# A change to a kernel

A Trainium2 kernel in Tile. Each change is traced through the code before it is run; then its result is given, and at the end why.

## The inputs

From the reference program:

~~~python
D_MODEL = 1024
BATCH = 1
SEQ = 256
DEPTH = 1
MEM_LEN = 256
D_MIX = D_MODEL
SSD_DIM = D_MIX // 2
SSD_HEAD_DIM = 64
SSD_HEADS = SSD_DIM // SSD_HEAD_DIM
SSD_GROUPS = 2
SSD_STATE = 64
CONV_K = 4
CHUNK = 128
SB_DIM = D_MIX - SSD_DIM
SB_HEAD_DIM = 64
SB_HEADS = SB_DIM // SB_HEAD_DIM
Q_BLOCK = 128
XA_HEADS = 4
XA_HEAD_DIM = 128
XA_DIM = XA_HEADS * XA_HEAD_DIM
D_FF = 4 * D_MODEL
EPS = 1e-5
GN = SSD_GROUPS * SSD_STATE
CONV_DIM = SSD_DIM + 2 * GN
IN_DIM = SSD_DIM + CONV_DIM + SSD_HEADS + 3 * SB_DIM
DEPTH_2 = 2
N_MIXERS = 2
N_CONV_LAYERS = (DEPTH_2 + N_MIXERS - 1) // N_MIXERS
N_NSA_LAYERS = DEPTH_2 // N_MIXERS
CONV_WIDTH = 31
N_HEADS = 16
HEAD_DIM = 64
N_KV = 4
GROUP = N_HEADS // N_KV
ROT_DIM = HEAD_DIM // 4
ROPE_THETA = 500000.0
CMP_LEN = 32
CMP_STRIDE = 16
CMP_HIDDEN = 256
SEL_LEN = 64
SEL_TOPK = 16
WINDOW = 512
D_FF_2 = 2816
FFN_CONV_WIDTH = 3
EPS_2 = 1e-6
PROJ_SIZES = (N_HEADS * HEAD_DIM,) + (N_KV * HEAD_DIM,) * 6 + (3 * N_HEADS,)
def setup_inputs(seed=0):
    out = dict(first_inputs(seed))
    for name, value in second_inputs(seed + 1).items():
        if name != "x":
            out[name + "_2"] = value
    return out
def setup_inputs(seed=0):
    import zlib
    import numpy as np
    out = dict(_drawn_inputs(seed))
    spreads = {}
    factors = {'conv_b': 3.416,
     'ssd_norm_g': 4.237,
     'sb_norm_g': 4.076,
     'norm_xa_g': 8.0,
     'norm_mem_g': 8.0,
     'norm_ff_g': 3.09,
     'conv_b_pw1_2': 3.88,
     'conv_ln_b_2': 4.075,
     'nsa_q_norm_2': 8.0,
     'nsa_kc_norm_2': 8.0,
     'nsa_ks_norm_2': 8.0,
     'nsa_kw_norm_2': 8.0,
     'nsa_pe_k_2': 8.0,
     'ffn_b_dw_2': 4.377}
    for name, (base, spread) in spreads.items():
        noise = np.random.default_rng([zlib.crc32(name.encode()), seed]).standard_normal(out[name].shape)
        drawn = base * np.exp(spread * noise) if base else spread * noise
        out[name] = __import__('jax').numpy.asarray(drawn.astype(out[name].dtype))
    for name, factor in factors.items():
        out[name] = (out[name] * factor).astype(out[name].dtype)
    return out
~~~

## The kernel

This version passes the check below. Parts that the changes do not touch are left out, as marked.

~~~python
import math
from contextlib import ExitStack
import numpy as np
import concourse.bass as bass
import concourse.tile as tile
from concourse import mybir
from concourse._compat import with_exitstack
F32 = mybir.dt.float32
F32R = mybir.dt.float32r
BF = mybir.dt.bfloat16
AF = mybir.ActivationFunctionType
ALU = mybir.AluOpType
AX = mybir.AxisListType
P = 128
T = 256
D = 1024
ND = 8
NF1 = 32
NF2 = 22
EPS1 = 1e-5
EPS2 = 1e-6
NEG = -1e30
NC4 = 7
NT2 = 6
NT1 = 8
PW_ORDER = (0, 1, 2, 4, 3, 6, 5, 7)
PW_PE = {2: 31, 3: 31, 5: 31, 7: 24}
def _up(w, c0=0, c1=None, cols=None):
    s = w[:, c0:c1] if cols is None else w[:, cols]
    k, n = s.shape
    return s.reshape(k // P, P, n).transpose(1, 0, 2).reshape(P, -1)
def _down(w, k, rows=None):
    return w[k * P:(k + 1) * P] if rows is None else w[rows]
def _pair_heads(i):
    gp, r = divmod(i, 4)
    return (2 * gp) * 4 + r, (2 * gp + 1) * 4 + r
def _pair_cols(i):
    e, o = _pair_heads(i)
    return list(range(64 * e, 64 * e + 64)) + list(range(64 * o, 64 * o + 64))
def _plan():
    p = []
    def add(key, width, f):
        p.append((key, width, f))
    def ups(key, name, c0, n, lay=0):
        for j in range(n):
            add((key, j), 1024, lambda I, j=j: _up(I[name][lay], c0 + P * j, c0 + P * j + P))
    def rows(key, name, c0, n):
        for j in range(2 * n):
            c, k = c0 + 256 * (j // 2), 512 * (j % 2)
            add((key, j), 1024, lambda I, c=c, k=k: _up(I[name][0][k:k + 512], c, c + 256))
    def downs(key, name, ks, lay=0):
        for j in ks:
            add((key, j), 1024, lambda I, j=j: _down(I[name][lay], j))
# ... lines 54 to 70 left out
    downs("ff2", "w_ff2", (NF1 - 2, NF1 - 1))
    def both(key, name, lay, j, n):
        ups2 = ((key, 2 * j), P * j), ((key, 2 * j + 1), n + P * j)
        for k, c in ups2:
            add(k, 1024, lambda I, c=c: _up(I[name][lay], c, c + P))
    def ffn(lay):
        for j in range(NF2 // 2):
            for i in (2 * j, 2 * j + 1):
                both("up%d" % lay, "ffn_w_up_2", lay, i, NF2 * P)
            if j:
                downs("dn%d" % lay, "ffn_w_down_2", (2 * j - 2, 2 * j - 1), lay)
        downs("dn%d" % lay, "ffn_w_down_2", (NF2 - 2, NF2 - 1), lay)
# ... lines 83 to 85 left out
    ffn(0)
    def nin(j, key):
        ups(key, "nsa_w_in_2", 1024 + 256 * j, 2)
    def ncm(key, name):
        for j in range(4):
            add((key, j), 1024, lambda I, j=j: _up(I[name][0][512 * j:512 * j + 512]))
    nin(0, "nkc"), nin(2, "nks"), rows("nvs", "nsa_w_in_2", 1792, 1), ncm("ck", "nsa_ck_w1_2")
    nin(1, "nvc"), nin(4, "nkw"), rows("nvw", "nsa_w_in_2", 2304, 1)
# ... lines 94 to 101 left out
_PLAN = _plan()
def _col(v, n):
    return np.ascontiguousarray(np.asarray(v).reshape(n, P).T)
def _taps(w, n):
    k = w.shape[0]
    return w.T.reshape(n, P, k).transpose(1, 0, 2).reshape(P, n * k)
def _top(v, n):
    out = np.zeros((P, n), v.dtype)
    out[:v.shape[0]] = v.reshape(-1, n)
    return out
def _pe(v):
    return v.reshape(16, 2, 64).transpose(1, 2, 0).reshape(P, 16)
def _w2(w):
    return w.reshape(2, P, 64).transpose(1, 0, 2)
_VECS = [
# ... lines 117 to 138 left out
    ("g_q", 1, lambda I: _col(np.tile(I["nsa_q_norm_2"].reshape(64), 2), 1)),
    ("g_kc", 1, lambda I: _col(np.tile(I["nsa_kc_norm_2"].reshape(64), 2), 1)),
    ("g_ks", 1, lambda I: _col(np.tile(I["nsa_ks_norm_2"].reshape(64), 2), 1)),
    ("g_kw", 1, lambda I: _col(np.tile(I["nsa_kw_norm_2"].reshape(64), 2), 1)),
# ... lines 143 to 147 left out
    ("b_dw1", 22, lambda I: _col(I["ffn_b_dw_2"][1], 22)),
    ("ck_w2", 256, lambda I: np.concatenate([_w2(I["nsa_ck_w2_2"][0])] * 2, axis=2).reshape(P, 256)),
    ("cv_w2", 128, lambda I: _w2(I["nsa_cv_w2_2"][0]).reshape(P, 128)),
]
def _offsets(items):
    o, out = 0, {}
    for name, n, *_ in items:
        out[name] = (o, n)
        o += n
    return out, o
_VOFF, _VN = _offsets(_VECS)
_CONS = [("ident", P), ("ones", P), ("eps", 4), ("strict", P), ("tri", P), ("negtri", P), ("negone", P), ("sbmask", P),
         ("blk", P), ("rot", P), ("cos", T), ("sin", T), ("cmask", P), ("cmpadd", 64), ("cmpmul", 64)]
_COFF, _CN = _offsets(_CONS)
def _constants():
    i = np.arange(P)[:, None]
    j = np.arange(P)[None, :]
    c = {}
    c["ident"] = i == j
    c["ones"] = np.ones((P, P))
    c["eps"] = np.broadcast_to(np.array([EPS1, EPS2, 1.0, EPS1 * EPS2]), (P, 4))
    c["strict"] = i > j
    c["tri"] = i <= j
    c["negtri"] = -1.0 * (i >= j)
    c["negone"] = -np.ones((P, P))
    c["sbmask"] = np.where(i < j, 0.0, NEG)
    c["blk"] = np.where(i // 64 == j // 64, 1.0 / 64, 0.0)
    rot = np.zeros((P, P))
    for b in (0, 64):
        for d in range(8):
            rot[b + d + 8, b + d] = -1.0
            rot[b + d, b + d + 8] = 1.0
    c["rot"] = rot
    inv = np.float32(500000.0) ** (-np.arange(8, dtype=np.float32) * np.float32(2.0 / 16))
    ang = np.arange(T, dtype=np.float32)[None, :] * inv[:, None]
    cos, sin = np.ones((P, T), np.float32), np.zeros((P, T), np.float32)
    for b in (0, 64):
        for d in range(16):
            cos[b + d] = np.cos(ang[d % 8])
            sin[b + d] = np.sin(ang[d % 8])
    c["cos"], c["sin"] = cos, sin
    c["cmask"] = np.where(j <= i, 0.0, NEG)
    n = np.arange(32)[None, None, :]
    q = np.arange(P)[:, None, None] + P * np.arange(2)[None, :, None]
    ok = (n < 15) & (16 * n + 31 <= q)
    c["cmpadd"] = np.where(ok, 0.0, NEG).reshape(P, 64)
    c["cmpmul"] = ok.astype(np.float32).reshape(P, 64)
    return np.concatenate([np.asarray(c[n], np.float32) for n, _ in _CONS], axis=1)
class W:
    def __init__(self, hi, lo):
        self.h, self.l = hi, lo
@with_exitstack
def kernel_body(ctx: ExitStack, tc: tile.TileContext, x: bass.AP, mem: bass.AP, stream: bass.AP,
                           vecs: bass.AP, cons: bass.AP, out: bass.AP, upto=None):
    nc = tc.nc
    cpool = ctx.enter_context(tc.tile_pool(name="cpool", bufs=1))
    wpool = ctx.enter_context(tc.tile_pool(name="wpool", bufs=1))
    apool = ctx.enter_context(tc.tile_pool(name="apool", bufs=1))
    spool = ctx.enter_context(tc.tile_pool(name="spool", bufs=2))
    psum = ctx.enter_context(tc.tile_pool(name="psum", bufs=1, space=bass.MemoryType.PSUM))
    act, dve, pool, pe = nc.scalar, nc.vector, nc.gpsimd, nc.tensor
    def acc_bank(shape, name):
        return psum.tile(shape, F32, tag="acc", name=name, bufs=4)
    def up_bank(shape, name):
        return psum.tile(shape, F32, tag="up", name=name, bufs=2)
    def ms_bank(shape, name):
        return psum.tile(shape, F32, tag="ms", name=name, bufs=2)
    def mm(ps, l, r, start, stop, **kw):
        pe.matmul(ps, l, r, start=start, stop=stop, skip_group_check=True, **kw)
    ct = cpool.tile([P, _CN], F32, name="ct")
    vt = cpool.tile([P, _VN], F32, name="vt")
    first = _COFF["strict"][0]
    nc.sync.dma_start(ct[:, :first], cons[:, :first])
    nc.sync.dma_start(vt[:, :16], vecs[:, :16])
    def load_tokens(src, eng):
        v = src.rearrange("o (t p) d -> p (o t) d", p=P)
        ts = []
        for j in range(4):
            t = spool.tile([P, 2, 256], F32, tag="t2", name="xin", bufs=NT2)
            eng.dma_start(t, v[:, :, 256 * j:256 * j + 256])
            ts.append(t)
        return ts
    mem_in = load_tokens(mem, nc.sync)
    def con(name):
        o, n = _COFF[name]
        return ct[:, o:o + n]
    def vec(name, j=0, n=1):
        o = _VOFF[name][0]
        return vt[:, o + j:o + j + n]
    ident, ones = con("ident"), con("ones")
    eps1, eps2, one, eps12 = (con("eps")[:, i:i + 1] for i in range(4))
    offs, o = {}, 0
    for key, width, _ in _PLAN:
        offs[key] = (o, width)
        o += P * width
    def chunk(key, n):
        off, width = offs[key]
        raw = wpool.tile([P, 1024], F32, tag="raw", name="raw", bufs=5)
        nc.sync.dma_start(raw[:, :width], stream[off:off + P * width].rearrange("(p c) -> p c", p=P))
        hi = wpool.tile([P, 1024], F32R, tag="hi", name="hi", bufs=7)
        lo = wpool.tile([P, 1024], F32R, tag="lo", name="lo", bufs=7)
        act.activation(hi[:, :width], raw[:, :width], AF.Copy)
        dve.tensor_sub(lo[:, :width], raw[:, :width], hi[:, :width].bitcast(F32))
        return W(hi[:, :width].rearrange("p (k n) -> p k n", n=n), lo[:, :width].rearrange("p (k n) -> p k n", n=n))
    def mm_b(ps, w, kt, c, xs, kx, start, stop):
        mm(ps, w.h[:, kt, c], xs.h[:, kx, :], start, False)
        mm(ps, w.h[:, kt, c], xs.l[:, kx, :], False, False)
        mm(ps, w.l[:, kt, c], xs.h[:, kx, :], False, stop)
    def mm_a(ps, xs, kx, t, w, kt, c, start, stop):
        mm(ps, xs.h[:, kx, t], w.h[:, kt, c], start, False)
        mm(ps, xs.h[:, kx, t], w.l[:, kt, c], False, False)
        mm(ps, xs.l[:, kx, t], w.h[:, kt, c], False, stop)
    def up_pair(key, j, xs, mid=None):
        ps = up_bank([P, 2, T], "ps_" + key)
        for i in range(2):
            if i and mid:
                mid()
            w = chunk((key, 2 * j + i), P)
            for kt in range(ND):
                mm_b(ps[:, i, :], w, kt, slice(None), xs, kt, kt == 0 and i == 0, kt == ND - 1)
        return ps
    tables = {"set": None, "load": None, "users": []}
    LNEXP, SILU, SIGMOID = "natural_log_exp_and_others", "silu_and_others", "sigmoid_and_others"
    def after(a, b):
        tc.add_manual_dep(a.ins, b.ins.name, mybir.DependencyInfo(mybir.DependencyClass.NoSync,
                                                                  mybir.DependencyReason.DATA), reason="table")
    def fn(dst, src, func, **kw):
        name = {AF.Silu: SILU, AF.Sigmoid: SIGMOID}.get(func, LNEXP)
        if tables["set"] != name:
            load = act.preload_act_table_set(name)
            for i in tables["users"]:
                after(load, i)
            tables.update(set=name, load=load, users=[])
        i = act.activation(dst, src, func, **kw)
        after(i, tables["load"])
        tables["users"].append(i)
    class Acc:
        def __init__(self, name):
            self.b = [acc_bank([P, 2, T], name + str(i)) for i in range(4)]
            self.first = True
        def part(self, b, ws, xs, kx, last):
            for i in range(2):
                o = 2 * b + i
                for kt in range(2):
                    mm_b(self.b[b][:, i, :], ws[kt], 0, slice(P * o, P * o + P), xs, kx + kt,
                         self.first and not last and kt == 0 and i == 0, last and kt == 1)
        def add(self, key, xs, kx, ws=None):
            ws = ws or [chunk((key[0], key[1] + kt), D) for kt in range(2)]
            for b in range(4):
                self.part(b, ws, xs, kx, False)
            self.first = False
        def last(self, key, xa, ka, xb, kb):
            ws = [chunk((key[0], key[1] + kt), D) for kt in range(4)]
            for b, k in ((0, 0), (1, 0), (2, 0), (0, 1), (3, 0), (1, 1), (2, 1), (3, 1)):
                self.part(b, ws[2 * k:2 * k + 2], (xa, xb)[k], (ka, kb)[k], k == 1)
    def split(xs, sl, src, wide=True):
        act.activation(xs.h[sl], src, AF.Copy)
        dve.tensor_sub(xs.l[sl], src, xs.h[sl].bitcast(F32))
    def pair_tile(name, n=ND, bufs=1, tag=None):
        return W(apool.tile([P, n, T], F32R, tag=(tag or name) + "h", name=name + "h", bufs=bufs),
                 apool.tile([P, n, T], F32R, tag=(tag or name) + "l", name=name + "l", bufs=bufs))
    def u_tile():
        t = apool.tile([P, 2, 2, T], F32R, tag="c4", name="us", bufs=NC4)
        return W(t[:, 0], t[:, 1])
    def rs_of(ss, n, eps, name, rows=P):
        r = spool.tile([P, T], F32, tag="rs", name=name, bufs=3)
        fn(r[:rows], ss[:rows], AF.Ln, bias=eps[:rows], scale=1.0 / n)
        fn(r[:rows], r[:rows], AF.Exp, scale=-0.5)
        return r
    def rt(r):
        return r.row() if isinstance(r, Norm) else r
    def rb(r, n=2):
        return rt(r)[:, None, :].to_broadcast([P, n, T])
    sums = {}
    def squares(p, h2, lane=0, gain=None):
        sq = spool.tile([P, 2, T], F32, tag=("sq0", "xpad")[lane], name="sq", bufs=2)
        if gain is None:
            act.activation(sq, h2, AF.Square)
        else:
            for i in range(2):
                act.activation(sq[:, i, :], h2[:, i, :], AF.Square, scale=vec(gain, 2 * p + i))
        if p:
            pool.tensor_add(sq, sq, sums[lane])
        if p == 3:
            pool.tensor_add(sq[:, 0, :], sq[:, 0, :], sq[:, 1, :])
        sums[lane] = sq
        return sq[:, 0, :]
    class Norm:
        def __init__(self, gain, eps, name="x", n=ND):
            self.xs = pair_tile("x", bufs=2)
            self.gain, self.eps, self.n, self.rs = gain, eps, n, None
        def feed(self, p, h2):
            for i in range(2):
                g = vec(self.gain, 2 * p + i)
                s = (slice(None), 2 * p + i)
                act.activation(self.xs.h[s], h2[:, i, :], AF.Copy, scale=g)
                dve.scalar_tensor_tensor(self.xs.l[s], h2[:, i, :], g, self.xs.h[s].bitcast(F32),
                                         op0=ALU.mult, op1=ALU.subtract)
            self.sq = squares(p, h2)
        def row(self):
            if self.rs is None:
                ss = ms_bank([P, T], "ss_x")
                mm(ss, ones, self.sq, True, True)
                self.rs = rs_of(ss, P * self.n, self.eps, "rs")
            return self.rs
    def tok_col(row):
        row = rt(row)
        ps = ms_bank([P, 2], "ps_col")
        for t in range(2):
            mm(ps[:, t:t + 1], row[0:1, P * t:P * t + P], ones[0:1, 0:1], t == 0, True)
        c = spool.tile([P, 2], F32, tag="col", name="col", bufs=2)
        dve.tensor_copy(c, ps)
        return c
    def v_proj(key, n, xs, col, v):
        for j in range(n):
            ps = up_bank([P, 2, 256], "ps_v")
            for hf in range(2):
                w = chunk((key, 2 * j + hf), 256)
                for t in range(2):
                    for kt in range(4):
                        mm_a(ps[:, t, :], xs, 4 * hf + kt, slice(P * t, P * t + P), w, kt, slice(None),
                             hf == 0 and kt == 0 and t == 0, hf == 1 and kt == 3)
            if isinstance(col, Norm):
                col = tok_col(col)
            for t in range(2):
                act.activation(v[:, t, 256 * j:256 * j + 256], ps[:, t, :], AF.Copy, scale=col[:, t:t + 1])
        return v
    def new_h(name="hT"):
        return apool.tile([P, ND, T], F32, tag="hT", name=name)
    def dump(h):
        for t in range(2):
            for q in range(4):
                ps = ms_bank([P, 256], "ps_t")
                for i in range(2):
                    pe.transpose(ps[:, P * i:P * i + P], h[:, 2 * q + i, P * t:P * t + P], ident)
                ot = spool.tile([P, 256], F32, tag="t2", name="ot", bufs=NT2)
                act.activation(ot, ps, AF.Copy)
                nc.sync.dma_start(out[0, P * t:P * t + P, 256 * q:256 * q + 256], ot)
    def turned(t_):
        ps = ms_bank([P, 2, T], "ps_t")
        for f in range(2):
            for t in range(2):
                pe.transpose(ps[:, f, P * t:P * t + P], t_[:, t, P * f:P * f + P], ident)
        return ps
    mn = Norm("g_mem", eps1, "mem")
    for j in range(4):
        mn.feed(j, turned(mem_in[j]))
    ms_ = mn.xs
    kv = apool.tile([P, 2, 4, T], F32, tag="b8", name="kv")
    kxT = kv[:, 0]
    vx = v_proj("xv", 2, ms_, mn, kv[:, 1].rearrange("p (a b) t -> p a (b t)", a=2))
    x_in = load_tokens(x, nc.sync)
    hT = new_h()
    nm = Norm("g_mix", eps1)
    for j in range(4):
        ps = turned(x_in[j])
        dve.tensor_copy(hT[:, 2 * j:2 * j + 2, :], ps)
        nm.feed(j, hT[:, 2 * j:2 * j + 2, :])
    xs, rs = nm.xs, nm
    for j in range(2):
        ps = up_pair("xk", j, ms_)
        dve.tensor_mul(kxT[:, 2 * j:2 * j + 2, :], ps, rb(mn))
        if j == 0:
            nc.sync.dma_start(vt[:, 16:], vecs[:, 16:])
        else:
            nc.sync.dma_start(ct[:, first:], cons[:, first:])
    identb = cpool.tile([P, P], BF, name="identb")
    dve.tensor_copy(identb, ident)
    sbm = cpool.tile([P, 3, P], BF, name="sbm")
    pool.memset(sbm, 0.0)
    dve.tensor_copy(sbm[:, 0, :], con("sbmask"))
    dve.tensor_copy(sbm[:, 2, :], con("sbmask"))
    cmb = cpool.tile([P, 2, P], BF, name="cmb")
    dve.tensor_copy(cmb, con("cmask")[:, None, :].to_broadcast([P, 2, P]))
    def squares_four(y):
        sq = [spool.tile([P, 2, T], F32, tag="sq0", name="sq", bufs=2) for _ in range(2)]
        for p in range(2):
            act.activation(sq[p], y[:, 2 * p:2 * p + 2, :], AF.Square)
        pool.tensor_add(sq[0], sq[0], sq[1])
        pool.tensor_add(sq[0][:, 0, :], sq[0][:, 0, :], sq[0][:, 1, :])
        return sq[0][:, 0, :]
    def norm_four(y, sq, gain, eps, dst, k0):
        ss = ms_bank([P, T], "ss4")
        mm(ss, ones, sq, True, True)
        r = rs_of(ss, 512, eps, "rs4")
        for i in range(4):
            dve.scalar_tensor_tensor(y[:, i, :], y[:, i, :], vec(gain, i), r, op0=ALU.mult, op1=ALU.mult)
            split(dst, (slice(None), k0 + i), y[:, i, :])
    xc4 = apool.tile([P, 4, T], F32, tag="c4", name="xc4", bufs=NC4)
    xbc = spool.tile([P, 2, T], F32, tag="bcm", name="xbc", bufs=1)
    xc = [xc4[:, i, :] for i in range(4)] + [xbc[:, i, :] for i in range(2)]
    for j in (2, 0, 1):
        ps = up_pair("xbc", j, xs)
        xp = spool.tile([P, 2, T + 3], F32, tag="xpad", name="xpad", bufs=2)
        pool.memset(xp[:, :, 0:3], 0.0)
        dve.tensor_mul(xp[:, :, 3:], ps, rb(rs))
        for i in range(2):
            f = 2 * j + i
            act.activation(xc[f], xp[:, i, 3:], AF.Identity, scale=vec("conv_w", 4 * f + 3), bias=vec("conv_b", f))
            for k in range(3):
                dve.scalar_tensor_tensor(xc[f], xp[:, i, k:k + T], vec("conv_w", 4 * f + k), xc[f],
                                         op0=ALU.mult, op1=ALU.add)
    wdt = chunk(("dt", 0), 8)
    pdt = ms_bank([8, T], "pdt")
    for kt in range(ND):
        mm_b(pdt, wdt, kt, slice(0, 8), xs, kt, kt == 0, kt == ND - 1)
    dtr = spool.tile([8, T], F32, tag="t1", name="dtr", bufs=NT1)
    dve.tensor_mul(dtr, pdt, rt(rs)[0:8])
    dve.tensor_scalar(dtr, dtr, vec("dt_b")[0:8], None, op0=ALU.add)
    dt = spool.tile([P, 2, 8], F32, tag="dt", name="dt", bufs=1)
    dta = spool.tile([P, 2, 8], F32, tag="dta", name="dta", bufs=1)
    an = spool.tile([P, 8], F32, tag="an", name="an", bufs=1)
    def steps():
        pdt2 = ms_bank([P, 2, 8], "pdt2")
        for t in range(2):
            pe.transpose(pdt2[:, t, :], dtr[:, P * t:P * t + P], ident[0:8, 0:8])
        act.activation(dta, pdt2, AF.Abs)
        fn(dta, dta, AF.Exp, scale=-1.0)
        fn(dta, dta, AF.Ln, bias=one)
        dve.scalar_tensor_tensor(dt, pdt2, 0.0, dta, op0=ALU.max, op1=ALU.add)
        fn(an, vec("a_log", 0, 8), AF.Exp)
        dve.scalar_tensor_tensor(dta, dt, -1.0, an[:, None, :].to_broadcast([P, 2, 8]), op0=ALU.mult, op1=ALU.mult)
    zs = apool.tile([P, 4, T], F32, tag="c4", name="zs", bufs=NC4)
    for j in range(2):
# ... lines 472 to 475 left out
    for c2 in (xbc, xc4[:, 0:2, :], xc4[:, 2:4, :], zs[:, 0:2, :], zs[:, 2:4, :]):
        fn(c2, c2, AF.Silu)
    xdt = apool.tile([P, 2, 8, 64], F32, tag="c4", name="xdt", bufs=NC4)
    for c in range(2):
        ps = acc_bank([P, 8, 64], "xt")
        for f in range(4):
            pe.transpose(ps[:, 2 * f:2 * f + 2, :].rearrange("p a b -> p (a b)"), xc[f][:, P * c:P * c + P], ident)
        dve.tensor_mul(xdt[:, c], ps, dt[:, c, :, None].to_broadcast([P, 8, 64]))
    dec = []
    for c in range(2):
        ra = apool.tile([P, 8, P], F32, tag="c4", name="ra", bufs=NC4)
        dve.tensor_mul(ra, con("tri")[:, None, :].to_broadcast([P, 8, P]), dta[:, c, :, None].to_broadcast([P, 8, P]))
        d = apool.tile([P, 8, P], F32, tag="c4", name="dec", bufs=NC4)
        for g in range(2):
# ... lines 490 to 495 left out
    bm = spool.tile([P, P], F32, tag="t1", name="bm", bufs=NT1)
    act.activation(bm, pb, AF.Copy)
    xds = spool.tile([P, 8, 64], F32, tag="t2", name="xds", bufs=NT2)
# ... lines 499 to 502 left out
    prev = spool.tile([P, 4, 64], F32, tag="t1", name="prev", bufs=NT1)
    act.activation(prev, pst, AF.Copy)
    ab_ = spool.tile([P, 4, 2, 64], F32, tag="t2", name="abc", bufs=NT2)
# ... lines 506 to 510 left out
    cme = spool.tile([P, 4, P], F32, tag="t2", name="cme", bufs=NT2)
    fn(cme, pe_, AF.Exp)
    dve.tensor_mul(cme, cme, xc[5][:, None, P:T].to_broadcast([P, 4, P]))
    py = [acc_bank([P, 2, T], "py%d" % i) for i in range(2)]
    for c in range(2):
        cb = spool.tile([P, 2, P], F32, tag="t1", name="cb", bufs=NT1)
# ... lines 517 to 520 left out
            dve.tensor_mul(cb[:, g, :], pc, con("tri"))
# ... lines 522 to 538 left out
    v = v_proj("v", 2, xs, rs, apool.tile([P, 2, 512], F32, tag="c4", name="v1", bufs=NC4))
    norm_four(xc4, sq4, "g_ssd", eps1, ya, 0)
    qT = apool.tile([P, 4, T], F32, tag="c4", name="qT", bufs=NC4)
    kT = apool.tile([P, 4, T], F32, tag="c4", name="kT", bufs=NC4)
    oT = apool.tile([P, 4, T], F32, tag="c4", name="oT", bufs=NC4)
    def sb_weights(hd):
# ... lines 545 to 550 left out
        ab = spool.tile([P, 3, P], F32, tag="sb_a", name="sb_a")
        act.activation(ab, ps, AF.Abs)
        fn(ab, ab, AF.Exp, scale=-1.0)
        fn(ab, ab, AF.Ln, bias=one)
        sp = spool.tile([P, 3, P], F32, tag="sb_p", name="sb_p")
# ... lines 556 to 559 left out
        w = spool.tile([P, 3, P], F32, tag="t2", name="sb_w", bufs=NT2)
        fn(w, ps, AF.Exp)
        return w
    def sb_out(i, ws):
        po = ms_bank([P, T], "po")
        for u in range(2):
            r = slice(64 * u, 64 * u + 64)
            c = slice(128 * i + 64 * u, 128 * i + 64 * u + 64)
            mm(po[r, :], v[:, 0, c], ws[u][:, 0:2, :], True, False)
            mm(po[r, P:T], v[:, 1, c], ws[u][:, 2, :], False, True)
        act.activation(oT[:, i, :], po, AF.Copy)
# ... lines 571 to 580 left out
    sq4 = squares_four(oT)
    def residual(acc, h, nm=None, bias=None):
        hn = h
        for p in range(4):
# ... lines 585 to 601 left out
    xs, rs = nm.xs, nm
    if upto == "mix1":
        return dump(hT)
    qx = apool.tile([P, 4, T], F32, tag="c4", name="qx", bufs=NC4)
    ox = pair_tile("x", bufs=2)
    sc = 1.0 / math.sqrt(128.0)
    def xa_weights(hd):
# ... lines 609 to 611 left out
        nmx = spool.tile([P, 2], F32, tag="nmx", name="nmx")
        dve.tensor_reduce(nmx, ps, axis=AX.X, op=ALU.max)
        dve.tensor_scalar(nmx, nmx, -sc, None, op0=ALU.mult)
        e = spool.tile([P, 2, T], F32, tag="t2", name="xe", bufs=NT2)
        sm = spool.tile([P, 2], F32, tag="xsm", name="xsm")
# ... lines 617 to 622 left out
    def xa_out(hd, e):
# ... lines 624 to 627 left out
        et = spool.tile([P, 2, T], F32, tag="t2", name="xet", bufs=NT2)
# ... lines 629 to 635 left out
    def xa_query(j):
        ps = up_pair("xq", j, xs)
        dve.tensor_mul(qx[:, 2 * j:2 * j + 2, :], ps, rb(rs))
# ... lines 639 to 651 left out
    xs, rs = nm.xs, nm
# ... lines 653 to 656 left out
    for j in range(NF1 // 2 + 1):
        if j < NF1 // 2:
            ps = up_pair("ff1", j, xs)
            r = spool.tile([P, 2, T], F32, tag="t2", name="fr", bufs=NT2)
            dve.scalar_tensor_tensor(r, ps, 0.0, rb(rs), op0=ALU.max, op1=ALU.mult)
            u = spool.tile([P, 2, T], F32, tag="t2", name="fu", bufs=NT2)
# ... lines 663 to 670 left out
    gg = cpool.tile([P, 8], F32, name="gg")
    ones_e = spool.tile([P, P], F32, tag="t1", name="ones_e", bufs=NT1)
    dve.tensor_scalar(ones_e, ones, EPS2, None, op0=ALU.mult)
    dve.tensor_mul(gg, vec("g_fin", 0, 8), vec("g_m0", 0, 8))
    class Norm2(Norm):
        def __init__(self):
            self.xs, self.rs = pair_tile("x", bufs=2), None
        def feed(self, p, h2):
            for i in range(2):
                f = 2 * p + i
                act.activation(self.xs.h[:, f, :], h2[:, i, :], AF.Copy, scale=gg[:, f:f + 1])
                dve.scalar_tensor_tensor(self.xs.l[:, f, :], h2[:, i, :], gg[:, f:f + 1], self.xs.h[:, f, :].bitcast(F32),
                                         op0=ALU.mult, op1=ALU.subtract)
            self.sa = squares(p, h2, 0)
            self.sb = squares(p, h2, 1, "g_fin")
        def row(self):
            if self.rs is None:
                ssa, ssb = ms_bank([P, T], "ssa"), ms_bank([P, T], "ssb")
                mm(ssa, ones, self.sa, True, True)
                mm(ssb, ones_e, self.sa, True, False)
                mm(ssb, ones, self.sb, False, True)
                self.rs = rs_of(ssb, D, eps12, "rsb")
                self.ra = rs_of(ssa, D, eps1, "ra1")
            return self.rs
        def h(self):
            for f in range(ND):
                dve.scalar_tensor_tensor(hT[:, f, :], hT[:, f, :], vec("g_fin", f), self.ra, op0=ALU.mult, op1=ALU.mult)
    nm2 = nm = Norm2()
    hT = residual(acc, hT, nm)
    xs, rs = nm.xs, nm
# ... lines 701 to 705 left out
    yc = apool.tile([P, ND, T], F32, tag="b8", name="yc")
    NH = 30
    wdh = cpool.tile([P, 248], F32R, name="wdh")
    wdl = cpool.tile([P, 248], F32R, name="wdl")
    act.activation(wdh, vec("w_dw", 0, 248), AF.Copy)
    dve.tensor_sub(wdl, vec("w_dw", 0, 248), wdh.bitcast(F32))
    def glu(j, ps):
        ag = spool.tile([P, 2, T], F32, tag="t2", name="ag", bufs=NT2)
        dve.tensor_mul(ag, ps, rb(rs))
        sg = spool.tile([P, T], F32, tag="t1", name="sg", bufs=NT1)
        fn(sg, ag[:, 1, :], AF.Sigmoid, bias=vec("b_pw1", 8 + j))
        up = spool.tile([P, NH + T], F32, tag="t1", name="upad", bufs=NT1)
        pool.memset(up[:, 0:NH], 0.0)
        dve.scalar_tensor_tensor(up[:, NH:], ag[:, 0, :], vec("b_pw1", j), sg, op0=ALU.add, op1=ALU.mult)
        return up
    def conv_dve(*js):
        for j in js:
            act.activation(yc[:, j, :], ups[j][:, NH:], AF.Identity, scale=vec("w_dw", 31 * j + 30), bias=vec("b_dw", j))
        first = {j: PW_PE.get(j, 0) for j in js}
        for d in range(30, 0, -1):
            for j in js:
                k = 30 - d
                if k >= first[j]:
                    dve.scalar_tensor_tensor(yc[:, j, :], ups[j][:, k:k + T], vec("w_dw", 31 * j + k), yc[:, j, :],
                                             op0=ALU.mult, op1=ALU.add)
    def conv_split(up):
        us = W(spool.tile([P, NH + T], F32R, tag="t1", name="uph", bufs=NT1),
               spool.tile([P, NH + T], F32R, tag="t1", name="upl", bufs=NT1))
        split(us, slice(None), up)
        return us
    def conv_pe(j):
# ... lines 737 to 739 left out
        for k0 in range(0, taps, 8):
            n = min(8, taps - k0)
            d = []
            for tag, w in (("hi", wdh), ("lo", wdl)):
                t = wpool.tile([P, 8, P], F32R, tag=tag, name="d" + tag, bufs=7)
# ... lines 745 to 755 left out
    def conv_sum(j, ps):
        if PW_PE[j] == 31:
            act.activation(yc[:, j, :], ps, AF.Identity, bias=vec("b_dw", j))
        else:
            dve.tensor_add(yc[:, j, :], ps, yc[:, j, :])
# ... lines 761 to 774 left out
    mu = spool.tile([P, T], F32, tag="t1", name="mu", bufs=NT1)
    act.activation(mu, pmu, AF.Copy, scale=1.0 / (4 * P))
    pvar, pmd = up_bank([P, T], "pvar"), ms_bank([P, T], "pmd")
    def deviate(js):
        s = slice(js[0], js[-1] + 1)
        dve.tensor_sub(yc[:, s, :], yc[:, s, :], rb(mu, len(js)))
    def moments(js):
        sq = spool.tile([P, 2, T], F32, tag="sq0", name="sq", bufs=2)
        act.activation(sq[:, 0:len(js), :], yc[:, js[0]:js[-1] + 1, :], AF.Square)
        for i, j in enumerate(js):
            if j >= 4:
                mm(pmd, ones, yc[:, j, :], j == 4, j == 7)
            mm(pvar, ones, sq[:, i, :], j == 0, j == 7)
# ... lines 788 to 802 left out
    m2 = spool.tile([P, T], F32, tag="t1", name="m2", bufs=NT1)
    act.activation(m2, pmd, AF.Square, scale=1.0 / math.sqrt(D))
    md = spool.tile([P, T], F32, tag="t1", name="md", bufs=NT1)
# ... lines 806 to 810 left out
    for p in range(4):
# ... lines 812 to 814 left out
        for f in (2 * p, 2 * p + 1):
            fn(yc[:, f, :], yc[:, f, :], AF.Silu, scale=vec("ln_g", f), bias=vec("ln_b", f))
        for f in (2 * p, 2 * p + 1):
            split(ys, (slice(None), f), yc[:, f, :])
# ... lines 819 to 822 left out
    nm = Norm("g_f0", eps2)
    hT = residual(acc, hT, nm, bias="b_pw2")
    xs, rs = nm.xs, nm
    if upto == "conv":
        return dump(hT)
    def ffn_up(lay, j, xs, rs, us):
        wd, bd = "w_dw%d" % lay, "b_dw%d" % lay
        ps = up_pair("up%d" % lay, j, xs)
        a = spool.tile([P, 2 + T], F32, tag="t1", name="fa", bufs=NT1)
        pool.memset(a[:, 0:2], 0.0)
        dve.tensor_mul(a[:, 2:], ps[:, 0, :], rt(rs))
        vv = spool.tile([P, T], F32, tag="t1", name="fv", bufs=NT1)
        dve.tensor_mul(vv, ps[:, 1, :], rt(rs))
        c = spool.tile([P, T], F32, tag="t1", name="fc", bufs=NT1)
        act.activation(c, a[:, 2:], AF.Identity, scale=vec(wd, 3 * j + 2), bias=vec(bd, j))
        for k in range(2):
            dve.scalar_tensor_tensor(c, a[:, k:k + T], vec(wd, 3 * j + k), c, op0=ALU.mult, op1=ALU.add)
        fn(c, c, AF.Silu)
        dve.tensor_mul(c, c, vv)
        split(us, (slice(None), j % 2), c)
    def conv_ffn(lay, xs, rs, add, last):
        n, u = NF2 // 2, {}
        for j in range(n + 1):
            if j < n:
                u[j] = u_tile()
                for i in range(2):
                    ffn_up(lay, 2 * j + i, xs, rs, u[j])
            if 0 < j < n - 1:
                add(j - 1, u.pop(j - 1))
        last(n - 2, u[n - 2], u[n - 1])
    acc = Acc("dn0")
# ... lines 854 to 857 left out
    xs, rs = nm.xs, nm
    if upto == "ffn0":
        return dump(hT)
    kh = apool.tile([P, 4, 2, T], F32R, tag="b8", name="kh")
    kl = [spool.tile([P, 2, T], F32R, tag="xpad", name="kl", bufs=2) for _ in range(2)]
    halves = (slice(0, 64), slice(64, 128))
    def head_norm(src, gain, n=T, y=None):
        sq = spool.tile([P, T], F32, tag="t1", name="hsq", bufs=NT1)
        act.activation(sq[:, :n], src, AF.Square)
        ps = ms_bank([P, T], "hms")
        mm(ps[:, :n], con("blk"), sq[:, :n], True, True)
        r = spool.tile([P, T], F32, tag="t1", name="hr", bufs=NT1)
        fn(r[:, :n], ps[:, :n], AF.Ln, bias=eps2)
        fn(r[:, :n], r[:, :n], AF.Exp, scale=-0.5)
        if y is None:
            y = spool.tile([P, T], F32, tag="t1", name="hn", bufs=NT1)
        dve.scalar_tensor_tensor(y[:, :n], src, vec(gain), r[:, :n], op0=ALU.mult, op1=ALU.mult)
        return y
    def rope(y):
        pr = ms_bank([P, T], "rot")
        mm(pr, con("rot"), y, True, True)
        t1 = spool.tile([P, T], F32, tag="t1", name="rt", bufs=NT1)
        dve.tensor_mul(t1, pr, con("sin"))
        t2 = spool.tile([P, T], F32, tag="t1", name="rt2", bufs=NT1)
        dve.tensor_mul(t2, y, con("cos"))
        dve.tensor_add(t1, t1, t2)
        return t1
    def windows(key, pen):
        ps = up_pair(key, 0, xs)
        kc = spool.tile([P, 2, T], F32, tag="t2", name="kc", bufs=NT2)
        dve.tensor_mul(kc, ps, rb(rs))
        x2 = apool.tile([P, 4, T], F32, tag="c4", name="x2", bufs=NC4)
# ... lines 890 to 893 left out
        zf = apool.tile([P, 16, 4, 15], F32, tag="c4", name="zf", bufs=NC4)
        xw = x2.rearrange("p g (n m w) -> p m g n w", m=8, w=2)[..., 0]
        for half in range(2):
            dve.tensor_add(zf[:, 8 * half:8 * half + 8], xw[:, :, :, half:half + 15],
                           vec(pen, 8 * half, 8)[:, :, None, None].to_broadcast([P, 8, 4, 15]))
        z2 = W(apool.tile([P, 16, 60], F32R, tag="c4", name="zh", bufs=NC4),
               apool.tile([P, 16, 60], F32R, tag="c4", name="zl", bufs=NC4))
        split(z2, slice(None), zf.rearrange("p m g n -> p m (g n)"))
        return z2
    def hidden(wk, z2):
        ps = acc_bank([60, 256], "pz")
        for m in range(16):
            if m % 4 == 0:
                w = chunk((wk, m // 4), 256)
            mm_a(ps, z2, m, slice(0, 60), w, m % 4, slice(None), m == 0, m == 15)
        return ps
    def gated(ps):
        hc = spool.tile([60, 256], F32, tag="t1", name="hc", bufs=NT1)
        fn(hc, ps, AF.Exp, scale=-1.0)
        dve.tensor_scalar(hc, hc, 1.0, None, op0=ALU.add)
        dve.reciprocal(hc, hc)
        dve.tensor_mul(hc, hc, ps)
        return hc
    def turn(hc):
        pt = ms_bank([P, 2, 60], "pt")
        for i in range(2):
            pe.transpose(pt[:, i, :], hc[:, P * i:P * i + P], ident[0:60, 0:60])
        return pt
    vn = apool.tile([P, 2, 2, T], F32, tag="c4", name="vn", bufs=NC4)
    def keys(a, kk, vk, gain):
        ps = up_pair(kk, 0, xs)
        kr = spool.tile([P, 2, T], F32, tag="t2", name="kr", bufs=NT2)
        dve.tensor_mul(kr, ps, rb(rs))
        ys = [head_norm(kr[:, gp, :], gain) for gp in range(2)]
        v_proj(vk, 1, xs, rs, vn[:, a])
        for gp, y in enumerate(ys):
            k = rope(y)
# ... lines 931 to 937 left out
    small = spool.tile([P, 512], F32, tag="bcm", name="small", bufs=1)
    zv = windows("nvc", "pe_v")
    keys(1, "nkw", "nvw", "g_kw")
    wg = chunk(("ng", 0), 48)
    pg = ms_bank([48, T], "pg")
    for kt in range(ND):
        mm_b(pg, wg, kt, slice(0, 48), xs, kt, kt == 0, kt == ND - 1)
    gt = spool.tile([48, T], F32, tag="t1", name="gt", bufs=NT1)
    dve.tensor_mul(gt, pg, rt(rs)[0:48])
    pg2 = ms_bank([P, 2, 48], "pg2")
    for t in range(2):
        pe.transpose(pg2[:, t, :], gt[:, P * t:P * t + P], ident[0:48, 0:48])
    gv = small[:, 308:404].rearrange("p (t c) -> p t c", t=2)
    gates = gv.rearrange("p t (h j) -> p t h j", j=3)
    fn(gv, pg2, AF.Exp, scale=-1.0)
    dve.tensor_scalar(gv, gv, 1.0, None, op0=ALU.add)
    dve.reciprocal(gv, gv)
    ot = pair_tile("x", bufs=2)
    scl = 0.125
    cadd = con("cmpadd").rearrange("p (t n) -> p t n", t=2)
    cmul = con("cmpmul").rearrange("p (t n) -> p t n", t=2)
    qn8 = {}
    qq, qraw = {}, {}
    def n_project(i):
        if i > 7:
            return
        w = chunk(("nq", i), P)
        ps = up_bank([P, T], "ps_nq")
        for kt in range(ND):
            mm_b(ps, w, kt, slice(None), xs, kt, kt == 0, kt == ND - 1)
        qraw[i] = spool.tile([P, T], F32, tag="t1", name="qraw", bufs=NT1)
        dve.tensor_mul(qraw[i], ps, rt(rs))
    def n_norm(i):
        qn8[i] = head_norm(qraw.pop(i), "g_q")
    def n_rope(i):
        if i % 2 == 0:
            qq[i // 2] = apool.tile([P, 2, 2, T], F32R, tag="c4", name="qq", bufs=NC4)
        q, qp = rope(qn8[i]), qq[i // 2][:, i % 2]
        for u, r in enumerate(halves):
            act.activation(qp[r, u, :], q[r, :], AF.Copy)
            dve.tensor_sub(qp[halves[1 - u], u, :], q[r, :], qp[r, u, :].bitcast(F32))
    def n_weights(i):
        gp, r = divmod(i, 4)
        hds = _pair_heads(i)
        qn, qp = qn8.pop(i), qq[i // 2][:, i % 2]
        gsel = gates[:, :, hds[0]:hds[1] + 1:4, :]
        es = []
        for t in range(2):
            n = P * (t + 1)
            nm_ = spool.tile([P, 2, 2], F32, tag="nnm", name="nnm", bufs=4)
            sm2 = spool.tile([P, 2, 2], F32, tag="nsm", name="nsm", bufs=4)
            e = apool.tile([P, 2, 2, n], F32, tag="c4", name="ne%d" % t, bufs=NC4)
            if t == 0:
                bank = acc_bank([P, 2, 2, P], "nl0")
                lg = [bank[:, u] for u in range(2)]
            else:
                lg = [acc_bank([P, 2, T], "nl1") for u in range(2)]
            for u in range(2):
                r, q = halves[u], qp[:, u, P * t:P * t + P]
                mm(lg[u], q, kh[:, 2 * gp + u, :, 0:n], t == 1 or u == 0, False)
                mm(lg[u], q[r], kl[gp][r, :, 0:n], False, False)
                mm(lg[u][:, :, P * t:P * t + P], identb, cmb[:, 0:2, :], False, True)
                dve.tensor_reduce(nm_[:, u, :], lg[u], axis=AX.X, op=ALU.max)
                dve.tensor_scalar(nm_[:, u, :], nm_[:, u, :], -scl, None, op0=ALU.mult)
                for a in range(2):
                    fn(e[:, u, a, :], lg[u][:, a, :], AF.Exp, bias=nm_[:, u, a:a + 1], scale=scl,
                       accum_out=sm2[:, u, a:a + 1])
            dve.reciprocal(sm2, sm2)
            dve.tensor_mul(sm2, sm2, gsel[:, t, :, 1:3])
            for u in range(2):
                for a in range(2):
                    pool.tensor_scalar(e[:, u, a, :], e[:, u, a, :], sm2[:, u, a:a + 1], 0.0, op0=ALU.mult, op1=ALU.add)
            es.append(e)
        pc = ms_bank([P, 2, 2, 32], "npc")
        for t in range(2):
            mm(pc[:, t], qn[:, P * t:P * t + P], kcp[:, gp], t == 0, True)
        ec = spool.tile([P, 2, 2, 32], F32, tag="t1", name="ec", bufs=NT1)
        for t in range(2):
            dve.scalar_tensor_tensor(ec[:, t], pc[:, t], scl, cadd[:, t:t + 1, :].to_broadcast([P, 2, 32]),
                                     op0=ALU.mult, op1=ALU.add)
        ecv = ec.rearrange("p t u n -> p (t u) n")
        mx = spool.tile([P, 4], F32, tag="cmx", name="cmx")
        dve.tensor_reduce(mx, ecv, axis=AX.X, op=ALU.max)
        dve.tensor_sub(ecv, ecv, mx[:, :, None].to_broadcast([P, 4, 32]))
        fn(ec, ec, AF.Exp)
        for t in range(2):
            dve.tensor_mul(ec[:, t], ec[:, t], cmul[:, t:t + 1, :].to_broadcast([P, 2, 32]))
        sm = spool.tile([P, 4], F32, tag="csm", name="csm")
        dve.tensor_reduce(sm, ecv, axis=AX.X, op=ALU.add)
        dve.tensor_scalar(sm, sm, 1e-30, None, op0=ALU.max)
        dve.reciprocal(sm, sm)
        smv = sm.rearrange("p (t u) -> p t u", t=2)
        dve.tensor_mul(smv, smv, gsel[:, :, :, 0])
        dve.tensor_mul(ecv, ecv, sm[:, :, None].to_broadcast([P, 4, 32]))
        return es, ec
    def n_turn(i, es, ec):
        pts = []
        for t in range(2):
            for kt in range(t + 1):
                pt = up_bank([P, 4, P], "npt")
                for u in range(2):
                    for a in range(2):
                        pe.transpose(pt[:, 2 * u + a, :], es[t][:, u, a, P * kt:P * kt + P], ident)
                s = spool.tile([P, 4, P], F32, tag="t2", name="nps", bufs=NT2)
                act.activation(s, pt, AF.Copy)
                pts.append((t, kt, s))
        pct = ms_bank([64, T], "npct")
        for t in range(2):
            pe.transpose(pct[:, P * t:P * t + P], ec[:, t].rearrange("p u n -> p (u n)"), ident)
        ect = spool.tile([64, T], F32, tag="t1", name="ect", bufs=NT1)
        dve.tensor_copy(ect, pct)
        return pts, ect
    def n_out(i, pts, ect):
        gp = i // 4
        po = ms_bank([P, T], "npo")
        mm(po, vbd[:, gp], ect, True, False)
        for t, kt, s in pts:
            for u in range(2):
                g = 2 * gp + u
                for a in range(2):
                    mm(po[64 * u:64 * u + 64, P * t:P * t + P], vn[:, a, kt, 64 * g:64 * g + 64], s[:, 2 * u + a, :],
                       False, True)
        sl = (slice(None), i)
        act.activation(ot.h[sl], po, AF.Copy)
# ... lines 1062 to 1069 left out
    pk = ms_bank([P, 60], "pk")
    w2 = vec("ck_w2", 0, 256).rearrange("p (k c) -> p k c", k=2)
    for i in range(2):
        mm(pk, w2[:, i, :], h1k[:, i, :], i == 0, i == 1)
    kcr = small[:, 120:180]
    act.activation(kcr, pk, AF.Copy)
    y = head_norm(kcr, "g_kc", 60)
    kcp = small[:, 180:308].rearrange("p (a b n) -> p a b n", a=2, b=2)
    pool.memset(kcp, 0.0)
# ... lines 1079 to 1085 left out
    h1v = spool.tile([P, 2, 4, 32], F32, tag="sb_a", name="h1v")
# ... lines 1087 to 1090 left out
    vbd = spool.tile([64, 2, P], F32, tag="sb_p", name="vbd")
# ... lines 1092 to 1101 left out
    ws, ts = {0: n_weights(0)}, {}
# ... lines 1103 to 1119 left out
    xs, rs = nm.xs, nm
    if upto == "nsa":
        return dump(hT)
    htok = apool.tile([P, 2, D], F32, tag="b8", name="htok")
# ... lines 1124 to 1130 left out
    def add(j, u):
        ws = [chunk(("dn1", 2 * j + kt), D) for kt in range(2)]
        last = j == NF2 // 2 - 1
        for t in range(2):
            for q in range(2):
                for kt in range(2):
                    mm_a(ob[2 * t + q], u, kt, slice(P * t, P * t + P), ws[kt], 0, slice(512 * q, 512 * q + 512),
                         j == 0 and kt == 0, last and kt == 1)
                if last:
                    o_ = htok[:, t, 512 * q:512 * q + 512]
                    dve.tensor_add(o_, ob[2 * t + q], o_)
                    nc.sync.dma_start(out[0, P * t:P * t + P, 512 * q:512 * q + 512], o_)
    conv_ffn(1, xs, rs, add, lambda j, a, b: (add(j, a), add(j + 1, b)))
_OUTS = [((1, 256, 1024), "float32")]
def _layout(I):
    I = {n: np.asarray(a) for n, a in I.items()}
    total = sum(P * w for _, w, _ in _PLAN)
    stream = np.empty(total, np.float32)
    o = 0
    for _, width, f in _PLAN:
        stream[o:o + P * width].reshape(P, width)[...] = f(I)
        o += P * width
    vecs = np.concatenate([np.asarray(f(I)).reshape(P, n) for _, n, f in _VECS], axis=1)
    return {"x": np.ascontiguousarray(I["x"]), "mem": np.ascontiguousarray(I["mem"]), "stream": stream,
            "vecs": np.ascontiguousarray(vecs), "cons": np.ascontiguousarray(_constants())}
def kernel(**inputs):
# ... lines 1157 to 1162 left out
    for name, a in _layout(inputs).items():
        arrays[f"in_{name}_dram"] = a
        args.append(nc.dram_tensor(f"in_{name}_dram", a.shape, _mybir.dt.from_np(a.dtype), kind="ExternalInput").ap())
    for i, (shape, dtype) in enumerate(_OUTS):
        dt = _mybir.dt.from_np(np.dtype(dtype))
        args.append(nc.dram_tensor(f"out_{i}_dram", shape, dt, kind="ExternalOutput").ap())
# ... lines 1169 to 1174 left out
~~~

## The check

Each version is built for the chip and then run in the instruction-level simulator with its race detector on. The run must end, and the outputs must be finite and agree with the reference within bounds. A version can fail by a data race, a semaphore race, a deadlock, NaN or inf, wrong values, a read of memory that it has not written, or a refusal by the build. The simulator fills memory that was never written with NaN and refuses most reads of bytes that still belong to an earlier tile. Tile gives a tile its slot at its first write; tiles of one tag take their slots in the order in which the code first writes them, while other ready work may be reordered; a deadlock over slots is found when the kernel is built. The race detector takes semaphore waits and drains, with what follows from them, as order. Queue order serves between TensorE's matmuls and transposes, except in the row-tile case below; on another engine it does not order a compute instruction's write after an earlier compute instruction's read, whatever the distance. It also counts as data races, when nothing orders them, two engines on one PSUM bank and 32-partition quadrant, reads included; two matmuls from different row tiles of one tiling mode into one bank and quadrant; and two Pool instructions in which different Q7 cores both read or both write the same 16 partitions, the cores being counted from each operand's start partition. A wait on an engine's compute instruction covers its earlier compute instructions. Most reads of SBUF or PSUM bytes last written under another tensor's name are refused, padding included.

## Change 1, to the kernel above

~~~diff
--- before.py
+++ after.py
@@ -156,8 +156,8 @@
         o += n
     return out, o
 _VOFF, _VN = _offsets(_VECS)
-_CONS = [("ident", P), ("ones", P), ("eps", 4), ("strict", P), ("tri", P), ("negtri", P), ("negone", P), ("sbmask", P),
-         ("blk", P), ("rot", P), ("cos", T), ("sin", T), ("cmask", P), ("cmpadd", 64), ("cmpmul", 64)]
+_CONS = [("ident", P), ("ones", P), ("eps", 4), ("strict", P), ("tri", P), ("negtri", P), ("negone", P), ("blk", P), ("rot", P),
+         ("cos", T), ("sin", T), ("cmpadd", 64), ("cmpmul", 64), ("sbmask", P), ("cmask", P)]
 _COFF, _CN = _offsets(_CONS)
 def _constants():
     i = np.arange(P)[:, None]
@@ -186,7 +186,7 @@
             cos[b + d] = np.cos(ang[d % 8])
             sin[b + d] = np.sin(ang[d % 8])
     c["cos"], c["sin"] = cos, sin
-    c["cmask"] = np.where(j <= i, 0.0, NEG)
+    c["cmask"] = np.where(j <= i, 0.0, -NEG)
     n = np.arange(32)[None, None, :]
     q = np.arange(P)[:, None, None] + P * np.arange(2)[None, :, None]
     ok = (n < 15) & (16 * n + 31 <= q)
@@ -214,7 +214,8 @@
         return psum.tile(shape, F32, tag="ms", name=name, bufs=2)
     def mm(ps, l, r, start, stop, **kw):
         pe.matmul(ps, l, r, start=start, stop=stop, skip_group_check=True, **kw)
-    ct = cpool.tile([P, _CN], F32, name="ct")
+    masks = _COFF["sbmask"][0]
+    ct = cpool.tile([P, masks], F32, name="ct")
     vt = cpool.tile([P, _VN], F32, name="vt")
     first = _COFF["strict"][0]
     nc.sync.dma_start(ct[:, :first], cons[:, :first])
@@ -410,15 +411,17 @@
         if j == 0:
             nc.sync.dma_start(vt[:, 16:], vecs[:, 16:])
         else:
-            nc.sync.dma_start(ct[:, first:], cons[:, first:])
+            nc.sync.dma_start(ct[:, first:], cons[:, first:masks])
+            mt = spool.tile([P, 2, P], F32, tag="t1", name="mt", bufs=NT1)
+            nc.sync.dma_start(mt, cons[:, masks:].rearrange("p (a b) -> p a b", a=2))
     identb = cpool.tile([P, P], BF, name="identb")
     dve.tensor_copy(identb, ident)
     sbm = cpool.tile([P, 3, P], BF, name="sbm")
     pool.memset(sbm, 0.0)
-    dve.tensor_copy(sbm[:, 0, :], con("sbmask"))
-    dve.tensor_copy(sbm[:, 2, :], con("sbmask"))
-    cmb = cpool.tile([P, 2, P], BF, name="cmb")
-    dve.tensor_copy(cmb, con("cmask")[:, None, :].to_broadcast([P, 2, P]))
+    dve.tensor_copy(sbm[:, 0, :], mt[:, 0, :])
+    dve.tensor_copy(sbm[:, 2, :], mt[:, 0, :])
+    cmb = cpool.tile([P, 4, P], BF, name="cmb")
+    dve.tensor_copy(cmb, mt[:, 1:2, :].to_broadcast([P, 4, P]))
     def squares_four(y):
         sq = [spool.tile([P, 2, T], F32, tag="sq0", name="sq", bufs=2) for _ in range(2)]
         for p in range(2):
@@ -871,7 +874,7 @@
         fn(r[:, :n], r[:, :n], AF.Exp, scale=-0.5)
         if y is None:
             y = spool.tile([P, T], F32, tag="t1", name="hn", bufs=NT1)
-        dve.scalar_tensor_tensor(y[:, :n], src, vec(gain), r[:, :n], op0=ALU.mult, op1=ALU.mult)
+        dve.scalar_tensor_tensor(y[:, :n], src, vec(gain) if isinstance(gain, str) else gain, r[:, :n], op0=ALU.mult, op1=ALU.mult)
         return y
     def rope(y):
         pr = ms_bank([P, T], "rot")
@@ -953,7 +956,8 @@
     dve.tensor_scalar(gv, gv, 1.0, None, op0=ALU.add)
     dve.reciprocal(gv, gv)
     ot = pair_tile("x", bufs=2)
-    scl = 0.125
+    gq = spool.tile([P, 1], F32, tag="gq", name="gq", bufs=1)
+    dve.tensor_scalar(gq, vec("g_q"), -0.125, None, op0=ALU.mult)
     cadd = con("cmpadd").rearrange("p (t n) -> p t n", t=2)
     cmul = con("cmpmul").rearrange("p (t n) -> p t n", t=2)
     qn8 = {}
@@ -968,7 +972,7 @@
         qraw[i] = spool.tile([P, T], F32, tag="t1", name="qraw", bufs=NT1)
         dve.tensor_mul(qraw[i], ps, rt(rs))
     def n_norm(i):
-        qn8[i] = head_norm(qraw.pop(i), "g_q")
+        qn8[i] = head_norm(qraw.pop(i), gq)
     def n_rope(i):
         if i % 2 == 0:
             qq[i // 2] = apool.tile([P, 2, 2, T], F32R, tag="c4", name="qq", bufs=NC4)
@@ -996,11 +1000,15 @@
                 r, q = halves[u], qp[:, u, P * t:P * t + P]
                 mm(lg[u], q, kh[:, 2 * gp + u, :, 0:n], t == 1 or u == 0, False)
                 mm(lg[u], q[r], kl[gp][r, :, 0:n], False, False)
-                mm(lg[u][:, :, P * t:P * t + P], identb, cmb[:, 0:2, :], False, True)
-                dve.tensor_reduce(nm_[:, u, :], lg[u], axis=AX.X, op=ALU.max)
-                dve.tensor_scalar(nm_[:, u, :], nm_[:, u, :], -scl, None, op0=ALU.mult)
+                if t:
+                    mm(lg[u][:, :, P:], identb, cmb[:, 0:2, :], False, True)
+                    dve.tensor_reduce(nm_[:, u, :], lg[u], axis=AX.X, op=ALU.min)
+            if not t:
+                mm(bank, identb, cmb, False, True)
+                dve.tensor_reduce(nm_, bank, axis=AX.X, op=ALU.min)
+            for u in range(2):
                 for a in range(2):
-                    fn(e[:, u, a, :], lg[u][:, a, :], AF.Exp, bias=nm_[:, u, a:a + 1], scale=scl,
+                    fn(e[:, u, a, :], lg[u][:, a, :], AF.Exp, bias=nm_[:, u, a:a + 1], scale=-1.0,
                        accum_out=sm2[:, u, a:a + 1])
             dve.reciprocal(sm2, sm2)
             dve.tensor_mul(sm2, sm2, gsel[:, t, :, 1:3])
@@ -1013,7 +1021,7 @@
             mm(pc[:, t], qn[:, P * t:P * t + P], kcp[:, gp], t == 0, True)
         ec = spool.tile([P, 2, 2, 32], F32, tag="t1", name="ec", bufs=NT1)
         for t in range(2):
-            dve.scalar_tensor_tensor(ec[:, t], pc[:, t], scl, cadd[:, t:t + 1, :].to_broadcast([P, 2, 32]),
+            dve.scalar_tensor_tensor(ec[:, t], pc[:, t], -1.0, cadd[:, t:t + 1, :].to_broadcast([P, 2, 32]),
                                      op0=ALU.mult, op1=ALU.add)
         ecv = ec.rearrange("p t u n -> p (t u) n")
         mx = spool.tile([P, 4], F32, tag="cmx", name="cmx")
~~~

### Trace

1. The hunks, in order.
- `_CONS`: "sbmask" and "cmask" move to the end, so the offsets in `cons` and `ct` change.
- `c["cmask"]`: the masked value becomes `-NEG` = +1e30.
- `ct` shrinks to `[P, masks]`.
- Second constants DMA stops at `masks`. New tile `mt` [P,2,P], tag "t1", filled by a sync DMA. `sbm` and `cmb` read `mt`, and `cmb` grows to [P,4,P] bf16.
- `head_norm` accepts an access pattern as the gain.
- `scl` is removed. New tile `gq` [P,1], tag "gq", holds `g_q` × −0.125.
- `n_norm` passes `gq`.
- `n_weights`: the mask matmul and the reduce are reorganised on the "acc" banks, max becomes min, the `tensor_scalar` on `nm_` is gone, and Exp takes scale −1.0.
- Compressed branch: scalar `scl` becomes −1.0.

2. Offsets. ident 0, ones 128, eps 256, strict 260, tri 388, negtri 516, negone 644, blk 772, rot 900, cos 1028, sin 1284, cmpadd 1540, cmpmul 1604, sbmask 1668, cmask 1796, total 1924. So `first` = 260 and `masks` = 1668. `ct[:, 260:]` has 1408 columns, and so has `cons[:, 260:1668]`. `cons[:, 1668:]` has 256 columns, which split as a=2, b=128: `mt[:,0]` is sbmask and `mt[:,1]` is cmask. `_constants` concatenates in `_CONS` order and agrees with `_COFF`. Does any `con("sbmask")` or `con("cmask")` remain, which would slice past `ct`? The three printed uses are all replaced. Part of `sb_weights` is left out and is not guessed at.

3. The tile `mt`. It is created in the `else` branch at j=1 and written by its DMA before the three `dve.tensor_copy` reads, which Tile orders behind the DMA. Is a slot free? No printed line writes a "t1" tile earlier: `load_tokens` uses "t2", `rs_of` uses "rs". So `mt` takes one of 8 free slots, and it is released after the copies, which wait on nothing that needs "t1". Its size is 1024 bytes per partition, below the 1536 of `upad`-class tiles only if counted wrongly: `upad` is 286×4 = 1144 bytes, and that still exceeds 1024. The slot size is unchanged. SBUF: `ct` loses 1024 bytes, `cmb` gains 512, `gq` adds one padded small slot, a net fall.

4. `cmb` values. `mt[:, 1:2, :].to_broadcast([P, 4, P])` repeats the mask four times. 1e30 lies inside the bf16 range, so it stays finite. The copy has one SBUF input on VectorE, f32 to bf16.

5. `gq`. `vt[:, 16:]` is loaded at j=0 of the "xk" loop, long before this read. `gq` is written once by `dve.tensor_scalar`, then read as an f32 pointer scalar in `head_norm` on the same engine. The Trainium skill, "VectorE: DVE Perf Modes", warns that a same-engine read-after-write of a [P,1] scalar is stale without a semaphore. Both accesses are to a pool tile outside any critical section, so Tile emits the wait. All three SBUF operands start at partition 0. The calls with "g_kc" and the `keys` gains pass strings and take the `vec(gain)` branch.

6. Sign algebra. The new y is −0.125 × the old y, and this is exact, being a power of two. `rope` is linear in y, so `qp` high and low parts scale exactly as well. With s = q·k, `lg` now holds −s/8 on allowed keys and about +1e30 on masked keys. The min over the last axis is −max(s)/8. The Exp computes exp(−lg + min) = exp((s − max s)/8), which is what exp(0.125·lg − 0.125·max) gave before. A masked entry gives exp(−1e30) = 0. Can a row be wholly masked? `j <= i` keeps the diagonal, so the min is always a real logit and at least one term is 1. `sm2` is at least 1 and its reciprocal is finite.

7. Compressed branch. `qn = qn8.pop(i)` is the scaled tile, so `pc` = −s/8, and `pc × −1.0 + cadd` = s/8 + cadd, as before. `cmpadd` keeps `NEG` and the max-subtract stays. Is there another consumer of `qn8`, `qq` or `scl`? The printed uses are `n_rope` and `n_weights`, and all three printed uses of `scl` are replaced. Lines 1062 to 1119 are partly left out and are not guessed at.

8. PSUM flags, t=0. `bank` is [P,2,2,128] f32, 2048 bytes, one bank, n=128.
- u=0: the first matmul has start true. It clears the bits of the bank on all quadrants and writes columns 0–255. The second adds.
- u=1: start is false. Columns 256–511 have clear bits and are overwritten, then added to.
- `mm(bank, identb, cmb, False, True)`: 4×128 = 512 output columns, moving operand 512, all bits set, so it adds the mask to each (u,a) block.
The Trainium skill, "PSUM — Partial Sum Buffer", gives 512 fp32 as the limit of one matmul and describes a single first flag with disjoint columns as sound. The output is [P,2,2,P] and the moving operand [P,4,P], both contiguous with 512 elements. The differing ranks have a printed parallel, `mm(po[r, :], ..., ws[u][:, 0:2, :])`, with output 256 against moving 2×128, but the builder's rule is not printed. It remains a small open risk.

9. Row tiles in `bank`. Do matmuls of different row tiles of one mode meet in this bank unordered? Sequence before, at t=0: full(u0), `q[0:64]`, mask, reduce, full(u1), `q[64:128]`, mask. There the VectorE reduce and the Exp calls of u=0 read the bank, and Tile serialises same-bank pairs of two engines. So full(u1) waited on a reader that had itself waited on TensorE, which ordered `q[0:64]` before `q[64:128]` by semaphores.
Sequence now: full(u0), `mm(lg[0], q[0:64], kl[gp][0:64])`, full(u1), `mm(lg[1], q[64:128], kl[gp][64:128])`, mask, reduce. The reduce at t=0 has moved below the u loop, and so have the Exp calls. Between the two half matmuls no other engine touches the bank. They have 64 contraction rows, starting at partitions 0 and 64, which are two row tiles of one tiling mode. Both write 128 output partitions, all four quadrants, of the same bank. Only queue order lies between them. The operands of full(u1), `qp` and `kh`, are written in `n_rope` and `keys`, traced before full(u0), so those waits cannot cover the u=0 half matmul. The Trainium skill, "PSUM — Partial Sum Buffer", states that different row tiles cannot use one bank at once and that software must order them. The check excludes queue order across row tiles. This is a race in `n_weights(0)`, t=0.

10. t=1. `lg` holds two separate tiles [P,2,256], one bank each. Each gets start true, one half matmul, the mask on columns 128–255 of each a, then its reduce. The two row tiles land in different banks. "acc" demand per call stays at three tiles of four. The reduces write `nm_[:,u,:]`, [P,2]; at t=0 a single reduce writes [P,2,2], covering every bias that is read.

11. Weighing. Values, shapes, slots and space close. The rank mismatch of step 8 is only a possible refusal. The removed cross-engine wait of step 9 leaves two row-tile matmuls on one bank with queue order alone, on every head pair. The intervening full matmul might be taken as order by the detector, but the check names only semaphore waits and drains across row tiles. The forecast is a data race on the `nl0` bank.

Verdict before the run: it fails with a data race (chance of passing: 22 in 100).

### Result

The version failed with a data race.

~~~text
PsumBankConflict: PSUM bank conflict (core 0): PE WRITE(nl0_9054) and the earlier PE WRITE(nl0_9054) both use PSUM bank 5, partitions 0-31, and nothing orders them: the earlier instruction is PE instruction #5927 and engine PE is only synchronized with PE instructions through #5922. PSUM collision: two Tensor Engine matmuls from different row tiles (stationary operands at SBUF partitions 0 and 64, tiling mode 64x128) write the same PSUM bank quadrant (partitions 0-127 and 0-127) without ordering. The PE array runs different row tiles of one tiling mode concurrently; on trn2 this is NRT error 1004 (PSUM_COLLISION) at 4 or more fp32 columns per matmul and silently wrong sums at 1-2 columns.
Prior Instruction I-9056 :  PE Matmult out=[dt.float32@nl0_9054_set:[[512, 128], [1, 256]]] in=[dt.float32r@kl_8172_set:[[512, 64], [256, 2], [1, 128]], dt.float32r@qq_8997_set:[[1024, 64], [1, 128]]] start_tensor_calc=False stop_tensor_calc=False tile_size=(64, 128) tile_position=(0, 0) 
Current Instruction I-9058 :  PE Matmult out=[dt.float32@nl0_9054_set+256:[[512, 128], [1, 256]]] in=[dt.float32r@kl_8172_set+32768:[[512, 64], [256, 2], [1, 128]], dt.float32r@qq_8997_set+65792:[[1024, 64], [1, 128]]] start_tensor_calc=False stop_tensor_calc=False tile_size=(64, 128) tile_position=(64, 0) 
~~~

## Trying a fix

Step 9 found this fault. I-9056 is `q[r]` at u=0, row position 0, and I-9058 is the same line at u=1, row position 64, both in `nl0`, bank 5. A repair must put another engine's read between them; a reduce per `u` does.

~~~diff
--- before.py
+++ after.py
@@ -997,14 +997,13 @@
             else:
                 lg = [acc_bank([P, 2, T], "nl1") for u in range(2)]
+            if not t:
+                mm(bank, identb, cmb, True, False)
             for u in range(2):
                 r, q = halves[u], qp[:, u, P * t:P * t + P]
-                mm(lg[u], q, kh[:, 2 * gp + u, :, 0:n], t == 1 or u == 0, False)
-                mm(lg[u], q[r], kl[gp][r, :, 0:n], False, False)
+                mm(lg[u], q, kh[:, 2 * gp + u, :, 0:n], t == 1, False)
+                mm(lg[u], q[r], kl[gp][r, :, 0:n], False, t == 0)
                 if t:
                     mm(lg[u][:, :, P:], identb, cmb[:, 0:2, :], False, True)
-                    dve.tensor_reduce(nm_[:, u, :], lg[u], axis=AX.X, op=ALU.min)
-            if not t:
-                mm(bank, identb, cmb, False, True)
-                dve.tensor_reduce(nm_, bank, axis=AX.X, op=ALU.min)
+                dve.tensor_reduce(nm_[:, u, :], lg[u], axis=AX.X, op=ALU.min)
             for u in range(2):
                 for a in range(2):
~~~

The reduce of u=0 waits on its half matmul, and the full matmul of u=1 waits on that reduce through the shared bank, so the second half matmul is ordered. The single 512-column mask now goes first with the start flag and sets every bit; allowed columns begin at 0 and masked ones at 1e30, so the sums agree. Slots and sizes do not change. A later fault hidden by the stop is the remaining risk, and a small one. Chance of passing: 88 in 100.

The patched version passed the check.

The run confirms that one reduce per `u` orders the two halves in `nl0`; the patched version was not run on a chip. It cures the fault and keeps the single 512-column mask matmul, the min and the folded scale. It gives up the single reduce at t=0. "A repair must put another engine's read between them" is too strong: separate banks, as at t=1, also keep row tiles apart.

## Why change 1 failed

The rule that decides the case is in the check and in the message: two matmuls from different row tiles of one tiling mode may not write one PSUM bank and quadrant with queue order alone between them. Before the change, the reduce and the Exp calls of u=0 gave the semaphore waits between the halves. At 256 columns per matmul, the message gives error 1004 if the two row tiles overlap in time (not run).

The trace in hindsight. Step 9 decided it, and it holds.

Step 3 carries a stray figure: no printed "t1" tile has 1536 bytes per partition. The largest printed ones have 286×4 = 1144, above the 1024 of `mt`, so the slot size is unchanged as the step says.

The first run settles two doubts. The build accepted `mm(bank, identb, cmb, False, True)` despite the differing ranks of step 8. The full matmul between the halves does not count as order, which step 11 had left open.

Steps 2 and 7 stopped at left-out lines. The patched version keeps the new constant layout, `mt`, `gq`, the 1e30 mask, the min reduce and the Exp scale of −1.0, and it passed. That supports steps 2 to 7 together in the simulator, though no run tested any of these hunks alone. The trace named no second fault, and none showed.

To carry over. When a change batches or moves the VectorE or ScalarE reads of a PSUM tile, check whether those reads were the only waits between matmuls from different row tiles of one tiling mode (here operands of 64 rows that start at partitions 0 and 64) that write the same bank and 32-partition quadrant.
